# A change to a kernel

A Trainium2 kernel in raw Bass. Each change is traced through the code before it is run; then its result is given, and at the end why.

## The inputs

From the reference program:

~~~python
D_MODEL = 2048
BATCH = 1
SEQ = 256
DEPTH = 1
DEC_BATCH = 8
DEC_SEQ = 16
PAST_LEN = 256
CHUNK = 64
N_META = 16
H_ATT = 4
DQK_ATT = 128
DV_ATT = 256
H_M = 4
DQK_M = 128
DV_M = 256
D_FF = 4 * D_MODEL
N_BUCKETS = 32
MAX_DISTANCE = 128
Q_BLOCK = 128
M_BLOCK = 64
EPS = 1e-6
NEG = -1e30
ATT_QK = H_ATT * 2 * DQK_ATT
ATT_V = H_ATT * DV_ATT
M_QK = H_M * DQK_M
M_V = H_M * DV_M
N_IN = 2 * ATT_QK + ATT_V + 2 * M_QK + M_V + 2 * H_M + M_V
kernel_name = 'hymba_diffattn_mlstm_stream_step'
_drawn_inputs = setup_inputs
def setup_inputs(seed: int = 0) -> dict:
    key = jax.random.key(seed)
    ks = jax.random.split(key, 32)
    f32 = jnp.float32
    def nrm(k, shape, s):
        return s * jax.random.normal(k, shape, f32)
    return {
        'x_prompt': nrm(ks[0], (BATCH, SEQ, D_MODEL), 1.0),
        'x_sample': nrm(ks[1], (DEC_BATCH, DEC_SEQ, D_MODEL), 1.0),
        'cache_k': nrm(ks[2], (DEPTH, DEC_BATCH, PAST_LEN, H_ATT, 2 * DQK_ATT), 1.0),
        'cache_v': nrm(ks[3], (DEPTH, DEC_BATCH, PAST_LEN, H_ATT, DV_ATT), 1.0),
        'state_C': nrm(ks[4], (DEPTH, DEC_BATCH, H_M, DV_M, DQK_M), 1.0),
        'state_n': nrm(ks[5], (DEPTH, DEC_BATCH, H_M, DQK_M), 1.0),
        'state_m': nrm(ks[6], (DEPTH, DEC_BATCH, H_M), 1.0),
        'meta_tokens': nrm(ks[7], (N_META, D_MODEL), 1.0),
        'rel_bias': nrm(ks[8], (N_BUCKETS, H_ATT), 0.5),
        'norm1_g': 1.0 + nrm(ks[9], (DEPTH, D_MODEL), 0.02),
        'w_in': nrm(ks[10], (DEPTH, D_MODEL, N_IN), D_MODEL ** -0.5),
        'b_i': nrm(ks[11], (DEPTH, H_M), 0.1),
        'b_f': 3.0 + nrm(ks[12], (DEPTH, H_M), 0.1),
        'q_norm_g': 1.0 + nrm(ks[13], (DEPTH, DQK_ATT), 0.02),
        'k_norm_g': 1.0 + nrm(ks[14], (DEPTH, DQK_ATT), 0.02),
        'lambda_q1': nrm(ks[15], (DEPTH, DQK_ATT), 0.1),
        'lambda_k1': nrm(ks[16], (DEPTH, DQK_ATT), 0.1),
        'lambda_q2': nrm(ks[17], (DEPTH, DQK_ATT), 0.1),
        'lambda_k2': nrm(ks[18], (DEPTH, DQK_ATT), 0.1),
        'subln_g': 1.0 + nrm(ks[19], (DEPTH, DV_ATT), 0.02),
        'mnorm_g': 1.0 + nrm(ks[20], (DEPTH, M_V), 0.02),
        'w_out': nrm(ks[21], (DEPTH, D_MODEL, D_MODEL), D_MODEL ** -0.5),
        'norm2_g': 1.0 + nrm(ks[22], (DEPTH, D_MODEL), 0.02),
        'w_up': nrm(ks[23], (DEPTH, D_MODEL, D_FF), D_MODEL ** -0.5),
        'w_down': nrm(ks[24], (DEPTH, D_FF, D_MODEL), D_FF ** -0.5),
    }
def setup_inputs(seed=0):
    import zlib
    import numpy as np
    out = dict(_drawn_inputs(seed))
    spreads = {}
    factors = {'q_norm_g': 4.987, 'k_norm_g': 2.852, 'subln_g': 5.732, 'mnorm_g': 8.0, 'norm2_g': 3.436}
    for name, (base, spread) in spreads.items():
        noise = np.random.default_rng([zlib.crc32(name.encode()), seed]).standard_normal(out[name].shape)
        drawn = base * np.exp(spread * noise) if base else spread * noise
        out[name] = __import__('jax').numpy.asarray(drawn.astype(out[name].dtype))
    for name, factor in factors.items():
        out[name] = (out[name] * factor).astype(out[name].dtype)
    return out
~~~

## The kernel

This version passes the check below. Parts that the changes do not touch are left out, as marked.

~~~python
import math
from contextlib import ExitStack
import concourse.bass as bass
from concourse import mybir
P = 128
D = 2048
KT = D // P
SEQ, BD, TD, PAST, META = 256, 8, 16, 256, 16
CHUNK = 64
NH, DQ, DV = 4, 128, 256
DFF = 4 * D
NS = BD * TD
NPR = META + SEQ
TOK = NS + NPR
ROWS = (NS, P, P, NPR - 2 * P)
# ... lines 16 to 18 left out
TAIL = ROWS[3]
KEYS = PAST + TD
ATTW = NH * 2 * DQ
N_MQ = 2 * ATTW + NH * DV
N_GATE = N_MQ + 2 * NH * DQ + NH * DV
# ... lines 24 to 54 left out
        self.of, self.count = {}, {}
    def add(self, key, bank):
        n = self.count.get(bank, 0)
        self.of[key] = (bank, n)
# ... lines 59 to 61 left out
STEPS = [x for n in range(BD) for x in (("p", n // 2, n % 2), n)]
# ... lines 63 to 66 left out
def w_parts(step):
    if is_stream(step):
        return [(0, P), (P, P), (None, P)]
    nk = keys_of(step)
    return [(at, min(P, nk - at)) for at in range(0, nk, P)]
FIRST_PAIR, PER_PAIR, TILE_LATER = 4, 8, 4
# ... lines 73 to 80 left out
DVX, DVN = DV + 2, DV + 4
PER_HEAD = 13
FIRST_HEAD = 2
def in_order(steps):
    return sorted(steps, key=lambda s: s[0])
def gate_plan():
    plan = [(n, "gate", n) for n in range(18)]
    plan += [(4, "rb", 0), (9, "rb", 1)]
    plan += [(1, "lamp", 0), (3, "lam", 0)]
    return in_order(plan)
# ... lines 91 to 93 left out
def att_plan():
    last = 4 * (T_HEADS - T_M) - 1
    plan = [(1, "mask", 0)]
    plan += [(4 * (j - AV_AHEAD), "av", j) for j in range(AV_AHEAD, 8)] + [(4 * j + 1, "ko", j) for j in range(8)]
    plan += [(4 * j + 2 + g, "ko_store", (j, g)) for j in range(8) for g in range(4)]
    for n, step in enumerate(STEPS):
        s = FIRST_PAIR + PER_PAIR * (n // 2) + TILE_LATER * (n % 2)
        if is_stream(step):
# ... lines 102 to 107 stand in the diff
    plan = [(FIRST_HEAD - 1, "enter", 0), (last + 1, "att_mix", 0), (last + 2, "att_mix", 1)]
    for h in range(NH):
        s = FIRST_HEAD + PER_HEAD * h
        for what, at in HEAD_AT:
            if what == "weigh" and h == NH - 1:
                at -= 1
            plan.append((s + at, "take", (h, int(what[4:]))) if what.startswith("take") else (s + at, what, h))
        plan.append((max(s + 12, last + 5 + h), "mix", h))
        if h:
            plan += [(s + at, "state_blocks", (h, i)) for i, at in enumerate(STATES_AT)]
    plan.append((FIRST_HEAD + PER_HEAD * (NH - 1) + 10, "nout", 0))
    return in_order(plan)
# ... lines 120 to 129 left out
class Side:
# ... lines 131 to 133 left out
    def __call__(self):
        self.slot += 1
        while self.due is not None and self.due <= self.slot:
# ... lines 137 to 140 left out
def plan_banks():
# ... lines 142 to 147 left out
    for _, what, n in GATE_PLAN:
# ... lines 149 to 160 left out
    for _, what, n in ATT_PLAN:
        if what == "av":
            u.add(("av", n), (2, 4)[n % 2])
        elif what == "scores":
            u.add(("s", STEPS[n], 0), 2)
            u.add(("s", STEPS[n], 1), 3)
        elif what == "turn":
            u.add(("w", STEPS[n]), 4)
        elif what == "out":
            u.add(("o", STEPS[n]), 5)
        elif what == "oturn":
            u.add(("oT", STEPS[n]), 1)
    u.add("nT", 1)
    for _, what, h in HEAD_PLAN:
# ... lines 175 to 193 left out
def build(nc, x_prompt, x_sample, cache_k, cache_v, state_C, state_n, state_m, meta_tokens, rel_bias, norm1_g,
# ... lines 195 to 200 left out
    with ctx:
        def sb(name, shape, dt=F32, scope=None):
            return (scope or ctx).enter_context(nc.sbuf_tensor(name, shape, dt))
# ... lines 204 to 211 left out
        state_blocks_d = nc.dram_tensor("state_blocks", [P, BD * NH, DV], F32).ap()
# ... lines 213 to 223 left out
        with ExitStack() as s:
            gz = sb("gz", [P, 4 * NH * DV], scope=s)
        with ExitStack() as s:
            av_rows = sb("av_rows", [P, 4, NH * DV], scope=s)
# ... lines 228 to 232 left out
        ident = sb("ident", [P, P])
        ones = sb("ones", [P, P])
        ones_r = sb("ones_r", [P, P], F32R)
        eps_col = sb("eps_col", [P, 1])
        rstd_x = sb("rstd_x", [P, TOK])
        o_rows = sb("o_rows", [P, 2, DV])
        ocol = sb("ocol", [P, 2, 6])
        with ExitStack() as s:
            C_blk = sb("C_blk", [P, BD, DV], scope=s)
        with ExitStack() as s:
            ko = sb("ko", [P, 2, 13, 32], scope=s)
        n_sq = sb("n_sq", [P, 2, TOK])
        n_y = sb("n_y", [P, 2, TOK])
        n_t = sb("n_t", [P, TOK])
        g1_rows = sb("g1_rows", [KT, P])
        g1 = sb("g1", [P, KT])
        g2 = sb("g2", [P, KT])
        g_q = sb("g_q", [P, 1])
        g_k = sb("g_k", [P, 1])
# ... lines 252 to 276 left out
        with ExitStack() as s:
            kc = sb("kc", [P, 4, 2 * PAST], scope=s)
            vc = sb("vc", [P, 2, 2, NH * DV], scope=s)
            with ExitStack() as s_n:
                n_hi = sb("n_hi", [P, 2, 2, TOK], F32R, scope=s_n)
                n_lo = sb("n_lo", [P, 2, 2, TOK], F32R, scope=s_n)
            kT = sb("kT", [P, 8, KEYS], scope=s)
            w_sb = sb("w_sb", [P, 2, KEYS], scope=s)
            w_new = sb("w_new", [P, 2, P], scope=s)
            wT = sb("wT", [P, 2, 3, P], scope=s)
            s_sb = sb("s_sb", [P, 2, KEYS], scope=s)
# ... lines 288 to 293 stand in the diff
            gmask = sb("gmask", [P, 2, P], scope=s)
            bmask = sb("bmask", [P, BD], scope=s)
            n_in = sb("n_in", [BD * NH, P], scope=s)
            v_blk = sb("v_blk", [P, 2, 4, 8, 32], scope=s)
            mo = sb("mo", [P, 2, 2, TOK], scope=s)
            og_abs = sb("og_abs", [P, 2, TOK], scope=s)
# ... lines 300 to 302 left out
            h_rows = sb("h_rows", [P, 3, DV], scope=s)
# ... lines 304 to 310 left out
            C_pout = sb("C_pout", [P, DV // 32, 32], scope=s)
# ... lines 312 to 326 left out
        def S(name):
            if name not in names:
                names[name] = sem(name)
            return names[name]
# ... lines 331 to 347 left out
        def done(e, *keys):
            for key in keys:
                b, n = uses[key]
                e.wait_ge(full[b], n + 1)
# ... lines 352 to 362 left out
        def load_rows(e, pair, j, w, krow, col, behind=None):
            for half in range(2):
                slot = 2 * j + half
                e.wait_ge(lo_ready, 8 * pair + 4 * j + 2 * half - 6)
                src = w[bass.ds(krow + half * 2 * P, 2 * P), bass.ds(col, 4 * P)]
                e.dma_start(raw[:, slot].rearrange("p (k c) n -> p k (c n)", k=2),
                            src.rearrange("(k p) n -> p k n", p=P)).then_inc(raw_landed[slot], 16)
                if behind:
                    behind(half)
        def split_hi(e, pair, j, after=None):
            for q in range(4):
# ... lines 374 to 380 left out
                e.activation(w_hi[:, q], raw[:, slot, 4 * (q % 2):4 * (q % 2) + 4, :], ACT.Copy).then_inc(hi_ready, 1)
                if after:
                    after(q)
        def split_lo(e, pair, j, after=None):
            for q in range(4):
                slot = 2 * j + q // 2
                e.wait_ge(hi_ready, 8 * pair + 4 * j + q + 1)
                e.tensor_tensor(w_lo[:, q], raw[:, slot, 4 * (q % 2):4 * (q % 2) + 4, :],
                                w_hi[:, q].bitcast(F32), ALU.subtract).then_inc(lo_ready, 1)
                if after:
                    after(q)
        def mm_tile(e, pair, j, hi, lo, before=None, after=None, at=slice(0, TOK), used=None, each=None):
            for q in range(4):
                out = acc[j][:, at]
                if q == 0 and not (isinstance(pair, int) and pair == 0):
                    e.wait_ge(acc_free, (2 * pair + j if used is None else used) - 1)
# ... lines 397 to 415 left out
        def mm_out(e, t, after=None):
# ... lines 417 to 538 left out
        def _(e):
            def dma(out, in_, name):
                return e.dma_start(out, in_).then_inc(S(name), 16)
            e.memset(ident[:], 0.0).then_inc(S("consts"), 1)
            e.memset(ones[:], 1.0).then_inc(S("consts"), 1)
            e.wait_ge(S("consts"), 2)
            e.affine_select(out=ident[:], in_=ident[:], compare_op=ALU.not_equal, fill=1.0, base=0,
# ... lines 546 to 549 left out
            dma(xn[0:TAIL, 3, later], x_prompt[0, 2 * P - META:SEQ, later], "x_small")
# ... lines 551 to 553 left out
            with nc.allow_non_contiguous_dma("small parameters, one element per partition"):
# ... lines 555 to 561 left out
                for n, l in enumerate((lambda_q1, lambda_k1, lambda_q2, lambda_k2)):
# ... lines 563 to 586 left out
                dma(bias_s[32 * h:32 * h + 32], bass.AP(tensor=bias_rows.tensor, offset=at - PAST,
                                                        ap=[[SPAN - 1, 32], [1, KEYS]]), "bias_in")
                for i in range(2):
                    dma(bias_p[:, h, i * QKEYS[0]:i * QKEYS[0] + QKEYS[i]],
                        bass.AP(tensor=bias_rows.tensor, offset=at - META - P * i,
                                ap=[[SPAN - 1, P], [1, QKEYS[i]]]), "bias_in")
# ... lines 593 to 599 stand in the diff
            e.wait_ge(S("m_out_made"), 2)
            with nc.allow_non_contiguous_dma("small"):
                dma(m_sample[0].rearrange("b h -> h b"), m_out[:, 0:BD], "m_stored")
                dma(m_prompt[0].rearrange("o h -> h o"), m_out[:, BD:BD + 1], "m_stored")
            e.wait_ge(S("rows_out"), 32)
            read_out(e, "gcols")
            e.memset(av_rows[:, 3], 0.0).then_inc(S("av_padded"), 1)
            for n in range(16):
                e.wait_ge(acc_free, 9 + n)
                j, at = n % 4, n // 4 * BD
# ... lines 610 to 615 stand in the diff
            dma(vp[0:2 * P].rearrange("(r p) n -> p r n", p=P), av_rows[:, 1:3], "v_stored")
            dma(vp[2 * P:NPR], av_rows[0:TAIL, 3], "v_stored")
            for b in range(2, BD):
                done(e, ("o", b - 2))
                load_values(b)
            e.wait_ge(S("rows_out"), 32)
# ... lines 622 to 626 left out
            def load_v_blocks(h):
# ... lines 628 to 637 left out
                dma(v_blk[0:32, h % 2, 3, :, 0:TAIL], bass.AP(tensor=mv_mo.tensor, offset=at + 2 * P,
                                                              ap=[[TOK, 32], [32 * TOK, 8], [1, TAIL]]), there)
            done(e, ("o", BD - 2))
            e.memset(v_blk[0:32, :, 3, :, TAIL:32], 0.0).then_inc(S("v_blk_padded"), 1)
            load_v_blocks(0)
            done(e, ("s", BD - 1, 1))
            dma(iwB[:], bass.AP(tensor=gate_rows.tensor, offset=2 * NH * TOK, ap=[[0, P], [TOK, NH], [1, NS]]),
                "ml_in")
            e.wait_ge(S("w_made"), len(STEPS))
            for x in range(2):
                e.wait_ge(S(f"ko_out{x}"), 16 * 4 * 4)
            done(e, ("o", STEPS[-1]))
# ... lines 650 to 700 left out
            def u_part(g, b, first=False):
# ... lines 702 to 709 left out
                for k in range(4):
                    e.wait_ge(S("u_hi_made"), KT * g + (4 * b + k + 1))
                    e.tensor_tensor(a_lo[:, 4 * b + k, LIVE], u_land[:, k], a_hi[:, 4 * b + k, LIVE].bitcast(F32),
                                    ALU.subtract).then_inc(S("u_lo_made"), 1)
# ... lines 714 to 716 left out
            for n, (r, c) in enumerate(Y_PLAN[:-3]):
# ... lines 718 to 808 left out
        def _(e):
            e.preload_act_table_set("natural_log_exp_and_others")
            e.dma_start(g1_rows[:], norm1_g[0].rearrange("(k p) -> k p", p=P)).then_inc(S("g1_in"), 16)
            for c in range(4):
# ... lines 813 to 818 left out
                if c == 0:
                    e.wait_ge(S("tail_zero"), 1)
                    e.dma_start(xn[0:TAIL, 3, cs], x_prompt[0, 2 * P - META:SEQ, cs]).then_inc(S("x_in0"), 16)
            read_out(e, "g1")
            def x_hi(ks):
                for k in ks:
                    b = take(e, ("xT", k))
                    e.activation(a_hi[:, k], b[:, 0:TOK], ACT.Copy, scale=g1[:, k:k + 1]).then_inc(S("x_hi_made"), 1)
# ... lines 827 to 833 left out
            def rows_and_gates(r):
                square_rows(r)
                if r == 1:
                    e.wait_ge(S("gw_in"), 16)
                    e.wait_ge(S("gw_padded"), 1)
                    e.activation(gw_hi, gw_raw[:], ACT.Copy).then_inc(S("gw_hi_made"), 1)
# ... lines 840 to 868 left out
            def n_square(u):
# ... lines 870 to 872 left out
                if u >= 2:
                    done(e, ("n", u - 2, 1))
                e.activation(n_sq[:, :, cols], zt[:, 2 * u:2 * u + 2, cols], ACT.Square).then_inc(S("n_sq_made"), 1)
                e.wait_ge(S("n_sq_made"), u + 1)
                e.activation(n_hi[:, u % 2, :, cols], n_sq[:, :, cols], ACT.Copy).then_inc(S("n_squared"), 1)
            def qk_norm(t, q):
# ... lines 879 to 882 left out
                elif q == 2:
                    if u:
                        e.wait_ge(S("n_done"), u)
# ... lines 886 to 892 left out
                    if u:
                        e.wait_ge(S("n_done"), u)
# ... lines 895 to 900 left out
            def att_work():
                for slot, what, n in ATT_PLAN:
                    yield slot
                    step = STEPS[n] if what in ("exp", "turn", *OUT_STEPS) else None
# ... lines 905 to 910 left out
                    elif what == "exp":
                        nk = keys_of(step)
                        e.wait_ge(S("neg_max"), n + 1)
                        for c in range(2):
                            last = e.activation(s_sb[:, c, 0:nk], s_sb[:, c, 0:nk], ACT.Exp, bias=smx[:, 1, c:c + 1],
                                                accum_out=smx[:, 2, c:c + 1])
                        last.then_inc(S("p_made"), 1)
                    elif what == "turn":
                        w = take(e, ("w", step))
                        if n >= 2:
                            done(e, ("o", STEPS[n - 2]))
                        parts = w_parts(step)
                        wide = [x for x in parts if x[1] == P]
                        ins = e.activation(wT[:, n % 2, 0:len(wide)].rearrange("p a q -> p (a q)"),
# ... lines 925 to 933 stand in the diff
                        if n >= 2:
                            done(e, ("oT", STEPS[n - 2]))
                        e.activation(o_rows[:, n % 2], o[:, 0:DV], ACT.Square,
                                     accum_out=ocol[:, n % 2, 0:1]).then_inc(S("o_squared"), 1)
                    elif what == "oroot":
                        c = ocol[:, n % 2]
# ... lines 940 to 945 left out
                        taken(e.activation(o_rows[:, n % 2], o[:, 0:DV], ACT.Copy, scale=c[:, 5:6]), ("o", step))
                    elif what == "oturn":
                        b = take(e, ("oT", step))
                        for half in range(2):
                            bh = b[:, half * P:(half + 1) * P]
                            if is_stream(step):
                                at = NPR + step * TD
                                ins = e.activation(zt[:, half:8:2, at:at + TD],
                                                   bh.rearrange("p (h q) -> p h q", q=32)[:, :, 0:TD], ACT.Copy,
                                                   scale=g_sub[:, half:half + 1])
                            else:
                                _, h, i = step
                                at = META + i * P
                                ins = e.activation(zt[:, 2 * h + half, at:at + P], bh, ACT.Copy,
# ... lines 960 to 965 left out
            def head_work():
                for slot, what, h in HEAD_PLAN:
                    yield slot
                    vo = None if what in ("take", "state_blocks") else mo[:, h % 2]
                    if what == "expo":
                        e.wait_ge(S("expo_pre"), h + 1)
                        for lo, hi_, r, n in ((0, P, 0, P), (P, EXPO_LATE, 1, P),
                                              (EXPO_LATE + P - META, EXPO_TAIL, 2, P),
                                              (EXPO_TAIL + P - TAIL, EXPO_TAIL + P, 3, TAIL)):
# ... lines 975 to 977 left out
                    elif what == "hsum":
                        if h:
                            done(e, ("hT", 1, h - 1))
                            e.wait_ge(S("h_scaled"), h)
                        e.wait_ge(S("h_step"), 9 * h + 2)
                        for x in range(3):
                            b = take(e, ("num", x, h))
                            last = e.activation(h_rows[:, x], b[:, 0:DV], ACT.Square, accum_out=hc[:, 0, x:x + 1])
# ... lines 986 to 1000 left out
                    elif what == "hroot":
# ... lines 1002 to 1006 left out
                        for x in range(3):
                            b = take(e, ("num", x, h))
                            taken(e.activation(h_rows[:, x], b[:, 0:DV], ACT.Copy, scale=hc[:, 8, x:x + 1]),
                                  ("num", x, h))
                    elif what == "mix":
                        read_out(e, ("hT", 0, h), ("hT", 1, h))
                        e.wait_ge(w_used, 4 * (T_OUT - 1) + 3 + h // 2)
                        for x in range(2):
                            e.activation(a_hi[:, 8 + 2 * h + x, LIVE], m1[:, h + 4 * x, LIVE],
                                         ACT.Copy).then_inc(S("mix_hi_made"), 1)
                    elif what == "att_mix":
                        e.wait_ge(w_used, 4 * (T_OUT - 1) + h + 1)
                        read_out(e, *[("oT", a) for a in STEPS])
                        for k in range(4 * h, 4 * h + 4):
                            e.activation(a_hi[:, k, LIVE], zt[:, k, LIVE], ACT.Copy).then_inc(S("mix_hi_made"), 1)
# ... lines 1022 to 1025 left out
            def new_x(t, q):
# ... lines 1027 to 1035 left out
                for k in x2_due(t, q):
                    x2_there_for(e, k)
                    e.activation(x2g_hi[:, k, LIVE], x2_part(k), ACT.Copy,
# ... lines 1039 to 1051 left out
            def u_hi(g, b):
                e.wait_ge(S("rows_landed"), 16 * (U_BLOCKS * g + b) + 16 * (X2_BLOCKS + 1))
                for k in range(4):
                    e.activation(a_hi[:, 4 * b + k, LIVE], u_land[:, k], ACT.Copy).then_inc(S("u_hi_made"), 1)
# ... lines 1056 to 1085 left out
        def _(e):
# ... lines 1087 to 1103 left out
            def gates_lo(q):
                if q == 2:
                    e.wait_ge(S("gw_hi_made"), 1)
                    tt(gw_lo, gw_raw[:], gw_hi.bitcast(F32), ALU.subtract).then_inc(S("gw_lo_made"), 1)
# ... lines 1108 to 1195 left out
            def gate_work():
                for slot, what, n in GATE_PLAN:
# ... lines 1198 to 1200 left out
                    elif what == "lamp":
                        tt(lamp[:, 0:1], lamv[:, 0:1], lamv[:, 1:2], ALU.mult)
                        tt(lamp[:, 1:2], lamv[:, 2:3], lamv[:, 3:4], ALU.mult).then_inc(S("lam_prod"), 1)
                        e.tensor_copy(rb_b[:], relb[:].to_broadcast([NH * BUCKETS, P])).then_inc(S("rb_b_made"), 1)
                    elif what == "lam":
                        read_out(e, "lam")
                        stt(nlam[:], lame[:, 1:2], -LAM_INIT, lame[:, 0:1], ALU.add,
                            ALU.subtract).then_inc(S("lam_ready"), 1)
# ... lines 1209 to 1240 left out
            def qk_norm(t, q):
# ... lines 1242 to 1247 left out
                elif q == 3:
# ... lines 1249 to 1255 left out
                    stt(pair, pair, (g_q if u < 4 else g_k)[:, 0:1], n_y[:, :, cols], ALU.mult,
                        ALU.mult).then_inc(S("n_done"), 1)
            def n_low(u):
                cols = pair_cols(u)
                e.wait_ge(S("n_squared"), u + 1)
                if u >= 2:
                    done(e, ("n", u - 2, 1))
                tt(n_lo[:, u % 2, :, cols], n_sq[:, :, cols], n_hi[:, u % 2, :, cols].bitcast(F32),
                   ALU.subtract).then_inc(S("n_low"), 1)
            def take_av(n):
                b = take(e, ("av", n))
                cs = slice(n * P, (n + 1) * P)
                e.tensor_copy(av_rows[:, 0:3, cs], b[:, 0:3 * P].rearrange("p (r n) -> p r n", n=P))
                taken(e.tensor_copy(av_rows[0:TAIL, 3, cs], b[0:TAIL, 3 * P:4 * P]), ("av", n))
# ... lines 1270 to 1272 left out
            e.wait_ge(S("av_padded"), 1)
# ... lines 1274 to 1279 left out
            def link(ins):
                links[0] += 1
                ins.then_inc(chain, 1)
                e.wait_ge(chain, links[0])
            def scores(n, b):
                nk = keys_of(b)
                if is_stream(b):
                    bias = bias_s[:, 0:nk]
                else:
                    bias = bias_p[:, b[1], b[2] * QKEYS[0]:b[2] * QKEYS[0] + nk]
                if n:
                    e.wait_ge(S("w_made"), n)
                for c in range(2):
                    s_ = take(e, ("s", b, c))
                    ins = e.tensor_tensor_reduce(s_sb[:, c, 0:nk], s_[:, 0:nk], bias, ATT_SCALE, -3.0e38,
# ... lines 1295 to 1298 left out
            def weights(n, b):
                nk = keys_of(b)
                e.wait_ge(S("p_made"), n + 1)
                link(e.reciprocal(smx[:, 3], smx[:, 2]))
                link(ts(smx[:, 3, 1:2], smx[:, 3, 1:2], nlam[:, 0:1], None, ALU.mult))
                if n >= 2:
                    done(e, ("w", STEPS[n - 2]))
                ws = w_sb[:, n % 2, 0:nk]
                link(ts(ws, s_sb[:, 0, 0:nk], smx[:, 3, 0:1], None, ALU.mult))
                ins = stt(ws, s_sb[:, 1, 0:nk], smx[:, 3, 1:2], ws, ALU.mult, ALU.add)
                if is_stream(b):
                    link(ins)
                    if b >= 2:
                        done(e, ("w", b - 2))
# ... lines 1313 to 1319 stand in the diff
                    done(e, ("num", 0, h - 1))
                elif i == 0:
                    done(e, ("o", STEPS[-2]))
                    e.wait_ge(S("v_stored"), 48)
                e.transpose(C_T[:, 2 * i:2 * i + 2, 0:DV].rearrange("p b (a r) -> p b a r", r=32),
                            C_blk[:, 2 * i:2 * i + 2].rearrange("p b (a d) -> p b a d", d=32)).then_inc(S("states_turned"), 1)
            def att_work():
                for slot, what, n in ATT_PLAN:
# ... lines 1328 to 1330 left out
                    elif what == "ko":
                        if n >= 2:
                            e.wait_ge(S(f"ko_out{n % 2}"), 16 * 4 * (n // 2))
                        e.wait_ge(S("n_done"), 8)
# ... lines 1335 to 1338 left out
                    elif what == "mask":
                        e.memset(w_new[:], 0.0).then_inc(S("w_new_zero"), 1)
# ... lines 1341 to 1343 left out
                    elif what == "key_blocks":
                        b, i = n
                        e.wait_ge(S(f"kc_in{i}"), 64 * (b + 1))
                        if i == 0 and b:
                            done(e, ("s", b - 1, 1))
                        elif i == 0:
                            done(e, ("n", 7, 1))
                        if i == 3:
                            q0 = NPR + b * TD
                            e.wait_ge(S("n_done"), 8)
                            e.tensor_copy(kT[:, :, PAST:KEYS], zt[:, 8:16, q0:q0 + TD])
                        e.transpose(kT[:, :, 0:PAST].rearrange("p c (x r) -> p x c r", r=32)[:, 2 * i:2 * i + 2],
# ... lines 1356 to 1361 stand in the diff
                        weights(n, STEPS[n])
                    elif what == "osum":
                        c = ocol[:, n % 2]
                        e.wait_ge(S("o_squared"), n + 1)
                        ts(c[:, 1:2], c[:, 0:1], 1.0 / DV, EPS, ALU.mult, ALU.add).then_inc(S("o_meaned"), 1)
                    elif what == "oroot":
                        c = ocol[:, n % 2]
                        e.wait_ge(S("o_rooted"), n + 1)
                        link(stt(c[:, 4:5], c[:, 3:4], c[:, 3:4], c[:, 1:2], ALU.mult, ALU.mult))
                        link(ts(c[:, 4:5], c[:, 4:5], -0.5 * (1.0 - LAM_INIT), 1.5 * (1.0 - LAM_INIT),
# ... lines 1372 to 1401 left out
            def turn_blocks(c):
# ... lines 1403 to 1408 left out
                for n, r in enumerate(Y_TURNS):
# ... lines 1410 to 1421 left out
            def decay(h):
                if h:
                    done(e, ("num", 2, h - 1))
                c = cB[:, h]
                e.tensor_copy(C_T[:, :, DV:DVX], nT[:, :, h:h + 1].to_broadcast([P, BD, DVX - DV]))
# ... lines 1427 to 1432 left out
                tt(expo[0:TAIL, EXPO_TAIL + P - TAIL:], c[0:TAIL, 2 * P:NPR], gmask[0:TAIL, 0, 0:TAIL],
# ... lines 1434 to 1438 left out
            def weigh(h):
# ... lines 1440 to 1442 left out
                late, tail = expo[:, EXPO_LATE + P - META:EXPO_TAIL], expo[0:TAIL, EXPO_TAIL + P - TAIL:]
                tt(late, late, sx[:, 128:272], ALU.mult)
                taken(tt(tail, tail, sx[0:TAIL, 272:288], ALU.mult), ("sx", h))
                sy = take(e, ("sy", h))
                taken(tt(expo[:, P:EXPO_LATE], expo[:, P:EXPO_LATE], sy[:, META:NPR], ALU.mult), ("sy", h))
            def state_keys(h):
                read_out(e, ("kn", h))
                if h:
                    done(e, ("cp", h - 1))
# ... lines 1452 to 1458 left out
            def h_mean(h):
                if h:
                    read_out(e, *[("num", x, h - 1) for x in range(3)])
                for x in range(3):
                    b = take(e, ("num", x, h))
                    ins = ts(hc[:, 1, x:x + 1], b[:, DV:DV + 1], -1.0, emcol[:, x, h:h + 1], ALU.mult, ALU.max)
                h_step(ins, h, 1)
                for x in range(3):
                    d = hc[:, 1, x:x + 1]
                    ins = tt(d, bank[uses["num", x, h][0]][:, DV:DV + 1], d, ALU.max)
# ... lines 1469 to 1473 left out
                ts(hc[:, 4], hc[:, 3], 1.0 / DV, EPS, ALU.mult, ALU.add).then_inc(S("h_meaned"), 1)
# ... lines 1475 to 1491 left out
            def new_rest(h):
# ... lines 1493 to 1495 left out
                e.transpose(C_pout[:].rearrange("p a d -> p (a d)"), b[:, 0:DV]).then_inc(S("Cp_made"), 1)
# ... lines 1497 to 1523 left out
            def head_work():
                for slot, what, h in HEAD_PLAN:
# ... lines 1526 to 1529 left out
                    elif what == "att_mix":
                        for k in range(4 * h, 4 * h + 4):
                            e.wait_ge(S("mix_hi_made"), k + 1)
                            tt(a_lo[:, k, LIVE], zt[:, k, LIVE], a_hi[:, k, LIVE].bitcast(F32),
                               ALU.subtract).then_inc(S("mix_lo_made"), 1)
# ... lines 1535 to 1564 left out
                    elif what == "og_late":
                        e.wait_ge(S("og_step"), 3 * h + 3)
                        stt(vo, vo, 0.0, og_abs[:], ALU.min, ALU.subtract).then_inc(S("og_log"), 1)
# ... lines 1568 to 1574 left out
                    elif what == "mix":
                        read_out(e, ("hT", 0, h), ("hT", 1, h))
                        for x in range(2):
                            k = 8 + 2 * h + x
                            e.wait_ge(S("mix_hi_made"), k + 1)
                            tt(a_lo[:, k, LIVE], m1[:, h + 4 * x, LIVE], a_hi[:, k, LIVE].bitcast(F32),
                               ALU.subtract).then_inc(S("mix_lo_made"), 1)
# ... lines 1582 to 1587 left out
            def new_x(t, q):
                for k in x2_due(t, q):
                    e.wait_ge(S("x2_hi_made"), k + 1)
                    stt(x2g_lo[:, k, LIVE], x2_part(k), g2[:, k:k + 1], x2g_hi[:, k, LIVE].bitcast(F32),
                        ALU.mult, ALU.subtract).then_inc(S("x2_lo_made"), 1)
# ... lines 1593 to 1668 left out
        def _(e):
            def mm(out, lhsT, rhs, start, stop):
                return e.matmul(out, lhsT, rhs, start=start, stop=stop, skip_group_check=True)
            def turn(key, blocks):
                b = fill(e, key)
                for at, src in blocks:
                    k, m = src.shape[0], src.shape[1]
                    last = e.transpose(b[0:m, at:at + k], src, ident[0:k, 0:k])
# ... lines 1677 to 1680 left out
            def turn_x(ks):
                for k in ks:
                    e.wait_ge(S(f"x_in{k // 4}"), 16 * X_PIECES[k // 4])
                    b = fill(e, ("xT", k))
                    for r in (1, 2, 3, 0):
                        last = e.transpose(b[:, STARTS[r]:STARTS[r] + P], xn[:, r, k * P:(k + 1) * P], ident[:])
                    filled(last, ("xT", k))
            def keep_busy(products):
                for n in range(products):
                    e.matmul(acc[1][:], ones[:], ones[:].rearrange("p (o n) -> p o n", o=1).to_broadcast([P, 4, P]),
# ... lines 1691 to 1703 left out
            for k in range(KT):
                w = gw[:, GATE_W * k:GATE_W * k + P]
                mm(gates[:, 0:TOK], w, a_hi[:, k], k == 0, False)
                last = mm(gates[:, 0:TOK], w, a_lo[:, k], False, k == KT - 1)
                if k == KT // 2 - 1:
                    e.wait_ge(S("diag_made"), 1)
                    b = fill(e, "rstd")
                    for r in range(4):
                        ins = mm(b[:, STARTS[r]:STARTS[r] + ROWS[r]], ones[:], diag[:, r, 0:ROWS[r]], True, True)
                    filled(ins, "rstd")
            filled(last, "gates")
            def gate_work():
                for slot, what, n in GATE_PLAN:
                    yield slot
                    if what == "lam":
                        e.wait_ge(S("lam_prod"), 1)
                        b = fill(e, "lam")
                        filled(mm(b[:, 0:2], ones[:], lamp[:], True, True), "lam")
                    elif what == "rb":
                        e.wait_ge(S("rb_b_made"), 1)
                        for h in range(NH):
                            rows = slice(BUCKETS * h, BUCKETS * (h + 1))
                            b = fill(e, ("rb", h, n))
                            filled(mm(b[:, 0:NPR], rb_b[rows], oh[rows, NPR * n:NPR * (n + 1)], True, True), ("rb", h, n))
                    elif n == 17:
                        e.wait_ge(S("rows_exp"), 3)
                        b = fill(e, "gcols")
                        for x, at in enumerate((NPR, META, META + P)):
                            e.transpose(b[0:P, 32 + NH * x:32 + NH * (x + 1)], emrow[0:NH, at:at + P], ident[0:NH, 0:NH])
                        for a, row in enumerate((arow, swrow)):
                            for r in range(4):
                                last = e.transpose(b[0:ROWS[r], 4 * (4 * a + r):4 * (4 * a + r) + NH],
                                                   row[0:NH, STARTS[r]:STARTS[r] + ROWS[r]], ident[0:NH, 0:NH])
# ... lines 1737 to 1744 left out
            def qk_sums(t, q):
# ... lines 1746 to 1748 left out
                elif q == 1:
# ... lines 1750 to 1752 left out
                    for x in range(2):
                        b, cols = fill(e, ("n", u, x)), pair_cols(u)
                        mm(b[:, cols], ones_r[:], n_hi[:, u % 2, x, cols], True, False)
                        filled(mm(b[:, cols], ones_r[:], n_lo[:, u % 2, x, cols], False, True), ("n", u, x))
# ... lines 1757 to 1759 left out
            def turn_rows(key, tile):
                b = fill(e, key)
                for at, src in row_blocks(tile):
                    last = e.transpose(b[0:src.shape[1], at:at + P], src, ident[:])
# ... lines 1764 to 1766 left out
            def scores(n, b):
                if is_stream(b):
                    e.wait_ge(S("blocks_turned"), 4 * b + 4)
                for c in range(2):
                    s_ = fill(e, ("s", b, c))
                    if is_stream(b):
                        q0 = NPR + b * TD
                        for h in range(NH):
# ... lines 1775 to 1777 left out
                            last = mm(out[:, 0:KEYS], q, kT[:, hc], True, True)
                    else:
                        _, h, i = b
                        hc, q0 = 2 * h + c, META + i * P
                        last = mm(s_[:, 0:QKEYS[i]], zt[:, hc, q0:q0 + P], zt[:, 8 + hc, 0:QKEYS[i]], True, True)
                    filled(last, ("s", b, c))
            def turn_weights(n, b):
# ... lines 1785 to 1792 stand in the diff
                read_out(e, ("w", b))
                parts = w_parts(b)
                if is_stream(b):
                    e.wait_ge(S(f"vc_in{b % 2}"), 64 * (b // 2 + 1))
                    for x, (at, width) in enumerate(parts):
                        for h in range(NH):
                            cs = slice(h * DV, (h + 1) * DV)
                            v = av_rows[:, 0, cs] if at is None else vc[:, b % 2, x, cs]
                            last = mm(o[32 * h:32 * h + 32, 0:DV], wT[:, n % 2, x, 32 * h:32 * h + 32], v,
# ... lines 1802 to 1810 stand in the diff
                turn(("oT", b), [(half * P, o_rows[:, n % 2, half * P:(half + 1) * P]) for half in range(2)])
            def att_work():
                for slot, what, n in ATT_PLAN:
                    yield slot
                    if what == "av":
                        turn_av(n)
                    elif what == "scores":
                        e.wait_ge(S("n_done"), 8)
                        scores(n, STEPS[n])
                    elif what == "turn":
                        turn_weights(n, STEPS[n])
                    elif what == "out":
                        out(n, STEPS[n])
                    elif what == "oturn":
                        turn_out(n, STEPS[n])
# ... lines 1826 to 1829 left out
            def numerators(h):
# ... lines 1831 to 1836 left out
                mm(b[:, 0:DVX], s_cols, v_rows[:, 0], True, False)
                for x in range(2):
                    for j in range(4):
                        ins = mm(b[32 * j:32 * j + 32, 0:DVX], q_iw[:, j, x], C_T[:, 2 * j + x], False, x == 1)
                filled(ins, ("num", 0, h))
                b = fill(e, ("num", 1, h))
                mm(b[:, 0:DVX], expo[:, P:2 * P], v_rows[:, 1], True, False)
                filled(mm(b[:, 0:DVX], expo[:, late:late + P], v_rows[:, 2], False, True), ("num", 1, h))
                b = fill(e, ("num", 2, h))
                mm(b[:, 0:DVX], expo[:, 2 * P:3 * P], v_rows[:, 1], True, False)
                mm(b[:, 0:DVX], expo[:, late + P:late + 2 * P], v_rows[:, 2], False, False)
                filled(mm(b[:, 0:DVX], expo[:, tail:tail + P], v_rows[:, 3], False, True), ("num", 2, h))
            def turn_heads(h):
                read_out(e, *[("num", x, h) for x in range(3)])
                for x in range(2):
                    turn(("hT", x, h), [(at, h_rows[:, r, x * P:(x + 1) * P])
                                        for r, at in enumerate((NPR, META, META + P))])
            def new_state(h):
# ... lines 1855 to 1857 left out
                for half in range(2):
                    for i in range(4):
                        rows = slice(32 * i, 32 * i + 32)
                        last = mm(banks[i][:, 2 * half * P:2 * (half + 1) * P], v_rows[rows, 0, half * P:(half + 1) * P],
# ... lines 1862 to 1864 left out
            def new_rest(h):
                b = fill(e, ("cp", h))
                for r in range(1, 4):
                    mm(b[:, 0:DVX], k_swp[:, r - 1], v_rows[:, r], r == 1, r == 3)
                last = mm(b[:, DVN:DVN + BD], k_rows[:], swm[:, h], False, True)
                filled(last, ("cp", h))
            def head_work():
                for slot, what, h in HEAD_PLAN:
# ... lines 1873 to 1879 left out
                    elif what == "scores":
                        q, k = m1[:, h], m1[:, 4 + h]
                        b = fill(e, ("sx", h))
                        mm(b[:, 0:128], k[:, SAMPLE], q[:, SAMPLE], True, True)
                        mm(b[:, 128:272], k[:, 128:256], q[:, 128:272], True, True)
                        filled(mm(b[0:TAIL, 272:288], k[:, 256:272], q[:, 256:272], True, True), ("sx", h))
                        b = fill(e, ("sy", h))
                        filled(mm(b[:, META:NPR], k[:, 0:128], q[:, META:272], True, True), ("sy", h))
# ... lines 1888 to 1895 left out
                    elif what == "nout":
                        read_out(e, ("cp", NH - 1))
                        b = fill(e, "nout")
                        filled(e.transpose(b[0:9 * NH, 0:P], n_new[:].rearrange("p b h -> p (b h)"), ident[:]), "nout")
# ... lines 1900 to 1905 left out
            def new_x(t, q):
                for k in x2_due(t, q):
# ... lines 1908 to 1910 left out
                    for r in range(3):
                        last = e.transpose(x2_bank(k)[:, Y_STARTS[r]:Y_STARTS[r] + P], y_rows[:, r, k * P:(k + 1) * P],
                                           ident[:])
# ... lines 1914 to 1971 left out
    given.update(onehot=bucket_onehot(), attn_mask=prompt_mask(), gate_mask=mlstm_masks(),
                 stream_mask=stream_of_row())
# ... lines 1974 to 1981 left out
~~~

## The check

Each version is built for the chip and then run in the instruction-level simulator with its race detector on. The run must end, and the outputs must be finite and agree with the reference within bounds. A version can fail by a data race, a semaphore race, a deadlock, NaN or inf, wrong values, a read of memory that it has not written, or a refusal by the build. The simulator fills memory that was never written with NaN and refuses most reads of bytes that still belong to an earlier tile.

## Change 1, to the kernel above

~~~diff
--- before.py
+++ after.py
@@ -102,6 +102,7 @@
             plan += [(s + at, "key_blocks", (step, i)) for i, at in enumerate(BLOCKS_AT)]
         plan += [(min(s + at, last), what, n) for what, at in STEP_AT]
     plan += [(at, "state_blocks", (0, i)) for i, at in enumerate(FIRST_STATES_AT)]
+    plan += [(FIRST_PAIR + 2 * PER_PAIR * h + (-1 if h == 0 else -2), "v_tails", h) for h in range(NH)]
     return in_order(plan)
 def head_plan():
     last = 4 * (T_OUT - T_HEADS - 1)
@@ -288,6 +289,9 @@
             bias_s = sb("bias_s", [P, KEYS], scope=s)
             bias_p = sb("bias_p", [P, NH, sum(QKEYS)], scope=s)
             smx = sb("smx", [P, 4, 2], scope=s)
+            w_tail = sb("w_tail", [P, P], F32R, scope=s)
+            wT_tail = sb("wT_tail", [P, P], F32R, scope=s)
+            v_tails = sb("v_tails", [P, 2, DV], F32R, scope=s)
             amask = s_sb
         with ExitStack() as s:
             cB = sb("cB", [P, NH, TOK], scope=s)
@@ -593,7 +597,7 @@
             dma(amask[:], attn_mask.rearrange("i p k -> p i k"), "bias_in")
             for b in range(2):
                 load_values(b)
-            e.memset(wT[:, 0, 2], 0.0).then_inc(S("wt_padded"), 1)
+            e.memset(w_tail[:].bitcast(F32), 0.0).then_inc(S("wt_padded"), 1)
             e.wait_ge(S("rows_exp"), 3)
             dma(gate_rows[0], crow[0:NH], "rows_out")
             dma(gate_rows[2, :, 0:NS], iwrow[0:NH, 0:NS], "rows_out")
@@ -610,6 +614,8 @@
                 dma(state_blocks_d[32 * j:32 * j + 32, at:at + BD].rearrange("r s (a d) -> r (s a) d", d=32),
                     bass.AP(tensor=state_C.tensor, offset=at * DV * DQ + 32 * j,
                             ap=[[DQ, 32], [32 * DQ, BD * 8], [1, 32]]), "blocks_stored")
+            e.wait_ge(S("n_done"), 8)
+            e.memset(v_tails[:].bitcast(F32), 0.0).then_inc(S("av_padded"), 1)
             read_out(e, *[("av", j) for j in range(8)])
             dma(v_sample[0].rearrange("b t h n -> (b t) (h n)"), av_rows[:, 0], "v_stored")
             vp = v_prompt[0, 0].rearrange("t h n -> t (h n)")
@@ -925,9 +931,7 @@
                                            w[:, 0:len(wide) * P], ACT.Copy)
                         if len(wide) < len(parts):
                             x = len(wide)
-                            if n == 0:
-                                e.wait_ge(S("wt_padded"), 1)
-                            ins = e.activation(wT[0:TAIL, n % 2, 2], w[0:TAIL, x * P:(x + 1) * P], ACT.Copy)
+                            ins = e.activation(wT_tail[:], w[:, x * P:(x + 1) * P], ACT.Copy)
                         taken(ins, ("w", step))
                     elif what == "osum":
                         o = take(e, ("o", step))
@@ -1313,7 +1317,23 @@
                         link(e.memset(w_new[:, b % 2, (b - 2) * TD:(b - 1) * TD], 0.0))
                     e.tensor_copy(w_new[:, b % 2, b * TD:(b + 1) * TD], w_sb[:, n % 2, PAST:KEYS]).then_inc(S("w_made"), 1)
                 else:
-                    ins.then_inc(S("w_made"), 1)
+                    link(ins)
+                    if n == 0:
+                        e.wait_ge(S("wt_padded"), 1)
+                    lone = ws[:, nk - TAIL:nk]
+                    link(e.tensor_copy(w_tail[:, 0:64].rearrange("p (x c) -> p x c", c=32)[:, :, 0:TAIL],
+                                       lone.rearrange("p (o c) -> p o c", o=1).to_broadcast([P, 2, TAIL])))
+                    tt(w_tail[:, 64:64 + TAIL], lone, w_tail[:, 0:TAIL].bitcast(F32),
+                       ALU.subtract).then_inc(S("w_made"), 1)
+            def split_tails(h):
+                if h == 0:
+                    e.wait_ge(S("av_padded"), 2)
+                else:
+                    done(e, ("o", STEPS[4 * h - 2]))
+                v, t = av_rows[0:TAIL, 2:4, h * DV:(h + 1) * DV], v_tails
+                link(e.tensor_copy(t[0:TAIL], v))
+                tt(t[32:32 + TAIL], v, t[0:TAIL].bitcast(F32), ALU.subtract)
+                e.tensor_copy(t[64:64 + TAIL], v)
             def state_blocks(h, i):
                 e.wait_ge(S("C_blk_in"), 16 * (h + 1))
                 if i == 0 and h:
@@ -1356,6 +1376,8 @@
                                     kc[:, i].rearrange("p (x c d) -> p x c d", x=2, d=32)).then_inc(S("blocks_turned"), 1)
                     elif what == "state_blocks":
                         state_blocks(*n)
+                    elif what == "v_tails":
+                        split_tails(n)
                     elif what == "scores":
                         scores(n, STEPS[n])
                     elif what == "weights":
@@ -1785,8 +1807,11 @@
                 e.wait_ge(S("w_made"), n + 1)
                 w = fill(e, ("w", b))
                 for x, (at, width) in enumerate(w_parts(b)):
-                    src = w_new[:, b % 2] if at is None else w_sb[:, n % 2, at:at + width]
-                    last = e.transpose(w[0:width, x * P:(x + 1) * P], src, ident[:])
+                    if width < P:
+                        src = w_tail[:].bitcast(F32)
+                    else:
+                        src = w_new[:, b % 2] if at is None else w_sb[:, n % 2, at:at + P]
+                    last = e.transpose(w[:, x * P:(x + 1) * P], src, ident[:])
                 filled(last, ("w", b))
             def out(n, b):
                 o = fill(e, ("o", b))
@@ -1802,9 +1827,9 @@
                                       x == 0, x == 2)
                 else:
                     _, h, i = b
-                    for x, (at, width) in enumerate(parts):
-                        last = mm(o[:, 0:DV], wT[:, n % 2, x if width == P else 2],
-                                  av_rows[:, 1 + x, h * DV:(h + 1) * DV], x == 0, x == len(parts) - 1)
+                    for x in range(len(parts) - 1):
+                        mm(o[:, 0:DV], wT[:, n % 2, x], av_rows[:, 1 + x, h * DV:(h + 1) * DV], x == 0, False)
+                    last = mm(o[:, 0:DV], wT_tail[:], v_tails[:, i], False, True)
                 filled(last, ("o", b))
             def turn_out(n, b):
                 read_out(e, ("o", b))
~~~

### Trace

1. The hunks in order.
 - `att_plan`: adds `("v_tails", h)` at slots 3, 18, 34, 50.
 - Allocation: `w_tail` and `wT_tail` (512 B per partition each) and `v_tails` (2048 B), all F32R, after `smx`.
 - GpSimd: the `wt_padded` memset moves from `wT[:, 0, 2]` to `w_tail`. A new memset of `v_tails` follows `n_done >= 8` and makes the second `av_padded` increment.
 - ScalarE `turn`: the narrow part is copied as 128x128 into `wT_tail`; the ScalarE wait on `wt_padded` is gone.
 - VectorE `weights`: a prompt step also fills `w_tail`; new `split_tails(h)` and its dispatch.
 - TensorE: full-width transposes; the last product of a prompt step is `wT_tail` by `v_tails[:, i]`.

2. Is the algebra right? For prompt i=0 the keys are 144 (128 + 16), so the tail is `av_rows[:, 2]`. For i=1 they are 272, so the tail is `av_rows[:, 3]`. `av_rows[0:TAIL, 2:4, ...]` puts tile 2+i into `v_tails[:, i]`. `w_tail` columns 0:16 and 32:48 hold the rounded weight and 64:80 the remainder. `v_tails` rows 0:16 hold the rounded value, 32:48 the remainder, 64:80 the rounded value again. The sum is hi·hi + hi·lo + lo·hi, and only lo·lo is lost, which is small. `lone = ws[:, nk - TAIL:nk]` is columns 128:144 or 256:272. Head columns `h * DV:(h + 1) * DV` match the wide products.

3. Is any byte unwritten? The memset covers all of `w_tail`, and each prompt step rewrites the same 48 columns, so the others stay zero. The transpose of [128,128] writes all 128 rows of `w[:, x*P:(x+1)*P]`. The end is at most 384 fp32, inside a 2 KiB bank. ScalarE then writes all of `wT_tail`. `v_tails` rows 16:32, 48:64 and 80:128 stay zero from the memset. Stream steps have odd n and write all three parts of `wT[:, 1]`; prompt steps no longer read part 2 of `wT[:, 0]`. The dropped memset has no remaining reader.

4. `w_tail` has one buffer; can n=2 overwrite it under the transpose of n=0? Prompt steps are n = 0, 2, ..., 14. `if n >= 2: done(e, ("w", STEPS[n - 2]))` precedes the writes, and that completion is the previous prompt's transpose. At n=0, VectorE waits on `wt_padded`. `link(ins)` finishes `ws`, the linked copy finishes the hi columns before the subtraction reads them, and the last `tt` raises `w_made`. TensorE waits `w_made >= n + 1`. At n=14 the guard is the transpose of step 12. Closed.

5. `wT_tail` also has one buffer. ScalarE runs `done(e, ("o", STEPS[n - 2]))` before writing, and the last matmul of `out(n - 2)` carries that fill. Its reader in `out(n)` follows `read_out(e, ("w", b))`, raised by `taken(ins, ...)`, whose `ins` is now the `wT_tail` copy. The wide copy precedes it in ScalarE's FIFO. Ordered.

6. `v_tails` reuse: readers for head h-1 are `STEPS[4h-4]` and `STEPS[4h-2]`. Split 1 waits for the output of step 2, split 3 for that of step 10. Inside the split, the first copy is linked before the subtraction. The last two writes carry no increment. The reader reaches them through a later VectorE `w_made` for step 4h, and the Trainium skill gives VectorE a strict FIFO queue; `weights` also contains linked instructions with waits before `w_made`. Step 4h has s = 4 + 16h, while the split is at 16h + 2 (or 3), so it comes first provided the `weights` offset is not negative.

7. Can the wait in split h>=1 deadlock? Step 4h-2 has s = 4 + 8(2h-1) = 16h - 4, so the split is at s+6. The `out` offset in `STEP_AT` is left out. `scores(n)` on VectorE waits `w_made >= n`, so `weights(n)` must be issued before `scores(n+1)`, four slots later. The VectorE work that `out(4h-2)` needs therefore looks to be ahead of s+6. Bank 5 must also be freed by step 4h-3's `oroot`, whose s is 16h-8, ten slots after which is the split. No printed line makes a cycle; a late `out` offset would be the danger.

8. Can split 0 deadlock? VectorE waits `av_padded >= 2` at slot 3. GpSimd reaches the second increment after `acc_free` 24 and `n_done` 8. `n_done` 8 is already needed by `ko` at slot 1. Query and key columns make 16 tiles of 128 and values 8, so `acc_free` 24 is their drain. Stream 0 at s=8 reads `av_rows[:, 0, cs]` for all heads, so all eight value tiles must be drained near the start of this plan. That puts the 24th drain at about slot 0. The exact `T_M` is left out. The two increments come from ordered GpSimd memsets, so the earlier VectorE wait for 1 remains unambiguous enough.

9. Does split 0 see its values? It reads columns 0:256, written by `take_av(0)` and `take_av(1)`. By the Trainium skill's vector page the DRAIN after each op does not make a same-engine read after write safe, so a wait is looked for here. `take_av(3)` waits on a TensorE fill of the bank last used by av 1, which waits for that bank's release. With `AV_AHEAD >= 3` this happens by slot 0; the need of stream 0 for all eight points there. The value is left out. Later splits are ordered through `done(("o", ...))`, and row 3's padding by `av_padded`.

10. Aliasing. `n_hi` and `n_lo` take 12,800 B over the region starting at `kT`. `kT` 8704 + `w_sb` 2176 + `w_new` 1024 + `wT` 3072 = 14,976 B, and the new tensors start after `s_sb`, the biases and `smx`, beyond the overlay. So the early memset of `w_tail` does not touch `n_hi`. The next scope starts again at the same base. `v_blk` keeps its offset near 8 KiB. The printed `C_T` write waits for `STEPS[-2]`, which is the last prompt step, so the new tensors are dead by then. Total space cannot be formed; growth of this scope is 3 KiB.

11. Legality. The subtraction's two SBUF inputs both start at partition 0, so the different-quadrant hazard does not arise; outputs start at 0, 32 and 64. F32R destinations come from copies or arithmetic, and the zero fills are memsets through an F32 view; zero is exact in either. Transposes use an F32 view with F32 `ident`. The output bank gets fp32 products with `start` only on the first, then one F32R product, all from TensorE over the same 128 partitions and 256 columns. Bits set by the first product make the last accumulate. The remaining doubt is a builder check on F32R bytes filled by a F32 memset; no printed line settles it.

12. No certain fault was met. The riskiest new access is the TensorE read of `v_tails` for a new head, closed by `done(e, ("o", STEPS[4 * h - 2]))` on one side and `w_made` on the other. Residual risks, in order: slot placement against hidden `STEP_AT`, then the F32R fill, then space. The forecast is a pass.

Verdict before the run: it passes the check (chance of passing: 74 in 100).

### Result

The version passed the check.

## Why change 1 passed

A near version failed with a data race:

~~~text
RaceCondition: Single-core race (core 0)
READ(v_tails) without proper synchronization with prior op WRITE(C_blk) that updates C_blk_in to 16, but this READ only waited on C_blk_in >= 0. The prior op is SDMA packets on HWDGE queue of SP (qSPDynamicHW) engines 0,1,2,3,4,5,6,7,8,9,10,11,12,13,14,15 (#225 on engine 0).
Prior Instruction I-1171 :  SP DMACopy wait:S[blocks_stored]>=256 out=[dt.float32@C_blk_set:[[2048, 128], [256, 8], [1, 256]]] in=[dt.float32@state_blocks_set:[[1024, 1024], [1, 1], [1, 256]]] queue=qSPDynamicHW mode=Copy oob_is_err=True cce_op=AluOpType.bypass single_packet=False ant_dge_precooked=False  update:S[C_blk_in]+=16
[cut]
~~~

From that version to this one:

~~~diff
--- before.py
+++ after.py
@@ -243,5 +243,4 @@
         with ExitStack() as s:
             ko = sb("ko", [P, 2, 13, 32], scope=s)
-            v_tails = sb("v_tails", [P, 2, 2, DV], F32R, scope=s)
         n_sq = sb("n_sq", [P, 2, TOK])
         n_y = sb("n_y", [P, 2, TOK])
@@ -293,4 +292,5 @@
             w_tail = sb("w_tail", [P, P], F32R, scope=s)
             wT_tail = sb("wT_tail", [P, P], F32R, scope=s)
+            v_tails = sb("v_tails", [P, 2, DV], F32R, scope=s)
             amask = s_sb
         with ExitStack() as s:
@@ -1329,7 +1329,7 @@
                 if h == 0:
                     e.wait_ge(S("av_padded"), 2)
-                elif h >= 2:
-                    done(e, ("o", STEPS[4 * (h - 2) + 2]))
-                v, t = av_rows[0:TAIL, 2:4, h * DV:(h + 1) * DV], v_tails[:, h % 2]
+                else:
+                    done(e, ("o", STEPS[4 * h - 2]))
+                v, t = av_rows[0:TAIL, 2:4, h * DV:(h + 1) * DV], v_tails
                 link(e.tensor_copy(t[0:TAIL], v))
                 tt(t[32:32 + TAIL], v, t[0:TAIL].bitcast(F32), ALU.subtract)
@@ -1830,5 +1830,5 @@
                     for x in range(len(parts) - 1):
                         mm(o[:, 0:DV], wT[:, n % 2, x], av_rows[:, 1 + x, h * DV:(h + 1) * DV], x == 0, False)
-                    last = mm(o[:, 0:DV], wT_tail[:], v_tails[:, h % 2, i], False, True)
+                    last = mm(o[:, 0:DV], wT_tail[:], v_tails[:, i], False, True)
                 filled(last, ("o", b))
             def turn_out(n, b):
~~~

`v_tails` must survive until the output product of `STEPS[14]`, the last prompt step. The change declares it in the scope of `kc` and `wT_tail`, and no line shows `C_blk` sharing those bytes.

The near version declared it after `ko`, in a scope opened just after the one holding `C_blk` had closed, so both begin at one base. `ko` takes 3328 B and the double `v_tails` 4096 B, ending at 7424, inside the 8192 B of `C_blk`.

The message shows the SP DMA writing `C_blk` after waiting `S[blocks_stored]>=256`, and a read of `v_tails` that waited only on `C_blk_in >= 0`. The cut text does not name the reader. It is likely a `v_tails[:, h % 2, i]` product or the read of `t[0:TAIL]` in `split_tails`. The deciding rule comes from the code's scopes and the message: two names over the same bytes need an order between their accesses.

The passing version has half the buffer, so head h may overwrite head h-1 only after its last reader. `done(e, ("o", STEPS[4 * h - 2]))` waits for `STEPS[2]`, `STEPS[6]` and `STEPS[10]`, the i=1 steps of heads 0 to 2. The later `w_made` orders the new values before their products. The run is a simulator pass; the chip was not run.

The trace in hindsight. The forecast was right. Steps 6 and 12 were right about the reuse of the one buffer: it is guarded by `STEPS[4h-2]` before the overwrite and `w_made` before the read. Step 10 placed the new tensors past the 12,800 B overlay (14,976 B before `s_sb`) and took up the later scope, but never asked about `C_blk`, where the near version broke.

Steps 7, 8 and 9 rested on left-out `STEP_AT`, `T_M` and `AV_AHEAD`. In step 8, the "24th drain at about slot 0" is a guess; the need of stream 0 gives only a later bound. The pass settles, for the simulator and build, the doubts on deadlock, the F32R fill and space.

To carry over. When a new long-lived buffer is put into a reused scope, add up its byte range against every buffer sharing that base, including DMA destinations, and compare its last read with their first write. When it is single-buffered, check that the overwrite waits for the last reader.
